# A change to a kernel

A Trainium2 kernel in raw Bass. Each change is traced through the code before it is run; then its result is given, and at the end why.

## The inputs

From the reference program:

~~~python
D_MODEL = 1024
BATCH = 1
SEQ = 256
DEPTH = 2
CTX_LEN = 256
GRID_W = 64
EPS = 1e-6
BR_WIDTH = D_MODEL // 2
N_BRANCH = 3
DA_SUB = 64
DA_VDIM = 2 * DA_SUB
DA_HEADS = BR_WIDTH // DA_VDIM
DA_QK = DA_HEADS * 2 * DA_SUB
BLOCK_Q = 128
ROPE_BASE = 10000.0
ROPE_NF = DA_SUB // 4
HY_WIDTH = BR_WIDTH
HY_SHORT = 3
HY_BANDS = 16
HY_EMB = 1 + 2 * HY_BANDS
HY_HIDDEN = 64
HY_TARGET = 1e-2
HY_FAST_DECAY = 0.3
HY_SLOW_DECAY = 1.5
HY_MIN_DECAY = math.log(HY_TARGET) / HY_SLOW_DECAY
HY_MAX_DECAY = math.log(HY_TARGET) / HY_FAST_DECAY
GM_WIDTH = BR_WIDTH
GM_GROUPS = 8
GM_CHUNK = 128
COL_K = 0
COL_V = COL_K + DA_QK
COL_Q = COL_V + BR_WIDTH
COL_GA = COL_Q + DA_QK
COL_HY = COL_GA + BR_WIDTH
COL_GB = COL_HY + 3 * HY_WIDTH
COL_GM = COL_GB + BR_WIDTH
COL_GC = COL_GM + 2 * GM_WIDTH
COL_MG = COL_GC + BR_WIDTH
COL_END = COL_MG + N_BRANCH * D_MODEL
DEPTH_2 = 1
HEAD_DIM = 64
ROPE_DIM = HEAD_DIM // 4
ROPE_THETA = 500000.0
NORM_EPS = 1e-6
ATTN_SCALE = HEAD_DIM ** -0.5
def setup_inputs(seed=0):
    out = dict(first_inputs(seed))
    for name, value in second_inputs(seed + 1).items():
        if name != "x":
            out[name + "_2"] = value
    return out
def setup_inputs(seed=0):
    import zlib
    import numpy as np
    out = dict(_drawn_inputs(seed))
    spreads = {}
    factors = {'ada_b': 2.77,
     'da_lambda': 6.628,
     'da_subln': 5.5,
     'hy_short_b': 3.892,
     'gm_ln_g': 8.0,
     'gm_ln_b': 8.0,
     'gm_bs': 3.044,
     'nsa_q_gain_2': 6.534,
     'nsa_kc_gain_2': 8.0,
     'nsa_ks_gain_2': 8.0,
     'nsa_kw_gain_2': 8.0,
     'nsa_pe_k_2': 8.0,
     'nsa_pe_v_2': 3.997,
     'moba_q_gain_2': 6.482,
     'moba_k_gain_2': 7.4,
     'g_ple_2': 3.849}
    for name, (base, spread) in spreads.items():
        noise = np.random.default_rng([zlib.crc32(name.encode()), seed]).standard_normal(out[name].shape)
        drawn = base * np.exp(spread * noise) if base else spread * noise
        out[name] = __import__('jax').numpy.asarray(drawn.astype(out[name].dtype))
    for name, factor in factors.items():
        out[name] = (out[name] * factor).astype(out[name].dtype)
    return out
~~~

## The kernel

This version passes the check below. Parts that the changes do not touch are left out, as marked.

~~~python
import math
import numpy as np
import concourse.bass as bass
from concourse import mybir
F32 = mybir.dt.float32
F32R = mybir.dt.float32r
I32 = mybir.dt.int32
ACT = mybir.ActivationFunctionType
ALU = mybir.AluOpType
AXX = mybir.AxisListType.X
P = 128
D = 1024
KT = D // P
TOK = 256
ALL = 2 * TOK
BR = 512
BT = BR // P
# ... lines 18 to 21 left out
SPLIT = 4
# ... lines 23 to 25 left out
FILL = [1] * 7 + [2], [1] * 8
# ... lines 27 to 41 left out
NCMP = 15
# ... lines 43 to 59 left out
def pi_parts():
    parts, rest = [], TWO_PI
    for _ in range(3):
        scale = 2.0 ** (8 - math.ceil(math.log2(rest)))
        part = math.floor(rest * scale) / scale
# ... lines 65 to 74 left out
        self.t, self.kind, self.l, self.j, self.n, self.use = t, kind, l, j, n, use
def plan():
    tiles, extra, uses = [], {}, 0
# ... lines 78 to 192 left out
class Kernel:
# ... lines 194 to 198 left out
    def __init__(self, nc, ins, out):
        self.nc, self.ins, self.out = nc, ins, out
        self.tiles, self.extra = plan()
        self.first = {}
        for T in self.tiles:
            self.first.setdefault((T.kind, T.l), T.t)
        self.sems, self.count, self.table, self.dry = {}, {}, {}, True
        self.memory()
        M, G = self.M, self.G
        self.pair_banks = ((M[0], M[1], M[2]), (M[3], G[2], G[3]))
# ... lines 209 to 215 stand in the diff
            assert key not in self.table, key
            self.table[key] = (sem, self.count[sem])
            return None, 1
        assert self.table[key] == (sem, self.count[sem]), key
        return self.sems[sem], 1
    def at(self, *key):
        if self.dry:
            return None, 0
        sem, value = self.table[key]
        return self.sems[sem], value
# ... lines 226 to 255 left out
    def memory(self):
        nc, sb = self.nc, self.sb
        self.G = [nc.alloc_psum_tensor(f"gemm_bank{i}", [P, 512], F32) for i in range(4)]
        self.M = [nc.alloc_psum_tensor(f"misc_bank{i}", [P, 512], F32) for i in range(4)]
        self.raw = sb("raw", [P, RAW, 1024])
        self.whi = sb("whi", [P, SPLIT, 1024], F32R)
        self.wlo = sb("wlo", [P, SPLIT, 1024], F32R)
        self.x = sb("x", [P, KT, ALL])
        at = nc.sbuf_base
        self.halves = sb("halves", [P, KT, 2 * ALL], F32R)
        self.halves_f = nc.alloc_sbuf_tensor_at("halves_f", [P, KT, 2 * ALL], F32, offset=at)
        self.hhi, self.hlo = self.halves[:, :, 0:ALL], self.halves[:, :, ALL:2 * ALL]
        at = nc.sbuf_base
        self.arena = sb("arena", [P, 24, ALL])
        self.arena_r = nc.alloc_sbuf_tensor_at("arena_r", [P, 24, ALL], F32R, offset=at)
        at = nc.sbuf_base
        self.y = sb("y", [P, 12, ALL])
        self.y_r = nc.alloc_sbuf_tensor_at("y_r", [P, 12, ALL], F32R, offset=at)
        self.tmp = sb("tmp", [P, 5, ALL])
        self.shared = sb("shared", [P, 2048])
        self.stat = sb("stat", [P, 40])
# ... lines 277 to 283 left out
        self.lam_e = [sb(f"lam_e{l}", [P, 4]) for l in range(DEPTH)]
# ... lines 285 to 324 left out
        self.cos, self.sin = self.x[:, 6, TOK:ALL], self.x[:, 7, TOK:ALL]
# ... lines 326 to 358 left out
    def three(self, out, w_hi, w_lo, r_hi, r_lo, first, last):
        mm = self.pe.matmul
        mm(out, w_lo, r_hi, start=first, stop=False)
        mm(out, w_hi, r_lo, start=False, stop=False)
        return mm(out, w_hi, r_hi, start=False, stop=last)
    def pe_feature_joined(self, T, bank, hi, lo, begun=None):
# ... lines 365 to 372 left out
    def pe_bank(self, use):
        if use >= 4:
            self.pe.wait_ge(*self.at("evac", use - 4))
        return self.G[use % 4]
# ... lines 377 to 379 left out
            self.pe.wait_ge(*self.at("tile_lo", T.t))
# ... lines 381 to 385 left out
            m.then_inc(*self.mark("tile_used", "used", T.t))
# ... lines 387 to 389 left out
            self.pe.wait_ge(*self.at("tile_lo", T.t))
# ... lines 391 to 395 left out
            m.then_inc(*self.mark("tile_used", "used", T.t))
            self.pe_next += 1
    def pe_feature(self, T, bank, hi, lo, begun=None, col=0):
# ... lines 399 to 412 left out
    def pe_tiles(self, n):
        for _ in range(n):
            self.pe_tile(self.tiles[self.pe_next])
            self.pe_next += 1
    def pe_tile(self, T):
# ... lines 418 to 424 left out
            pe.wait_ge(*self.at("tile_lo", T.t))
# ... lines 426 to 442 left out
        elif kind in ("k", "q", "hy", "gu", "gate", "esel", "zc", "head", "wout", "wout2", "pgate"):
# ... lines 444 to 447 left out
        elif kind in ("v", "gv", "vm", "vsg"):
            ntt, width = T.n // P, 280 if kind == "vsg" else 512
            order = [(i, kk) for i in range(ntt) for kk in range(2)] if j == 3 else [(i, kk) for kk in range(2) for i in range(ntt)]
            for i, kk in order:
# ... lines 452 to 454 left out
                if T.l:
                    tk = slice(i % 2 * P, (i % 2 + 1) * P)
                    h_hi, h_lo = self.hi(k, i // 2)[:, tk], self.lo(k, i // 2)[:, tk]
                else:
                    tk = slice(i * P, (i + 1) * P)
# ... lines 460 to 474 left out
        elif kind == "cmp":
            which, g = j
# ... lines 477 to 516 left out
        m.then_inc(*self.mark("tile_used", "used", T.t))
# ... lines 518 to 523 left out
        elif (l, g) in self.BESIDE:
# ... lines 525 to 543 left out
    def pe_sum(self, stage, k, n, first=None, last=None):
# ... lines 545 to 548 left out
        first, last = k == 0 if first is None else first, k == KT - 1 if last is None else last
        self.pe.wait_ge(*self.at("sq", stage, k))
        self.pe.matmul(self.sum_bank.get(stage, self.M[0])[:, 0:n], self.c["mean_all"], self.tmp[:, k % 2, 0:n], start=first, stop=last).then_inc(*self.mark("pe_sum", "summed", stage, k))
    def pe_pooled(self, stage, n):
        bank = self.sum_bank.get(stage, self.M[0])[:, 0:n]
# ... lines 554 to 581 left out
        for part in range(2):
# ... lines 583 to 606 left out
        for part in range(2):
# ... lines 608 to 624 left out
    def pe_quad(self):
        pe, n = self.pe, 0
        tiles = self.tiles[FRONT:FRONT + 4]
        for step, (i, k) in enumerate(QUAD):
            T = tiles[i]
            s, c = T.t % SPLIT, slice(k * P, (k + 1) * P)
            if k == 0:
                pe.wait_ge(*self.at("tile_lo", T.t))
                self.pe_bank(T.use)
# ... lines 634 to 636 left out
            m = self.three(self.G[T.use % 4][:, 0:T.n], self.whi[:, s, c], self.wlo[:, s, c], self.hhi[:, k, 0:T.n], self.hlo[:, k, 0:T.n], k == 0, k == KT - 1)
            if k == KT - 1:
                m.then_inc(*self.mark("tile_used", "used", T.t))
            if step in QUAD_ADA:
                self.pe_tiles(2)
            elif step == QUAD_HIDDEN:
                self.pe_hidden(0, 1)
            elif step in QUAD_TURN:
                self.pe_turn(*ASIDE[QUAD_TURN.index(step)])
        assert self.pe_next == FRONT
        self.pe_next += 4
    def rows(self, l, g):
        return self.front_rows if (l, g) in self.FRONT_GROUPS else self.late_rows
    def half(self, s):
        return slice(s * TOK, (s + 1) * TOK)
# ... lines 652 to 658 stand in the diff
            if k == 0:
                self.pe.wait_ge(*self.at("tile_lo", T.t))
                self.pe_bank(T.use)
            if k == n:
                self.pe.wait_ge(*self.at("h", 1, 0, k))
                n += 1
# ... lines 665 to 670 stand in the diff
        if side == 0:
            self.pe.wait_ge(*self.at("tile_lo", T.t))
            self.pe_bank(T.use)
# ... lines 674 to 677 left out
        if side:
            m.then_inc(*self.mark("tile_used", "used", T.t))
    def pe_cross_step(self, T, k, side):
        w, s = slice(k * P, (k + 1) * P), T.t % SPLIT
        return self.three(self.G[T.use % 4][:, self.half(side)], self.whi[:, s, w], self.wlo[:, s, w], self.hi(k, side), self.lo(k, side), k == 0, k == KT - 1)
    def pe_cross(self):
# ... lines 684 to 692 stand in the diff
        self.pe_next += 12
    def pe_first(self):
        self.pe_quad()
# ... lines 696 to 702 left out
    def units(self, l):
        parts = [(0, 0, ALL)] if l else [(0, 0, ALL), (TOK, TOK, TOK)]
        return [(part, h, i) for part in parts for h in range(HEADS) for i in range(2)]
    def pe_scores(self, l, u):
        (q_off, k_off, nkeys), h, i = self.units(l)[u]
        pe, q = self.pe, slice(q_off + i * P, q_off + (i + 1) * P)
        if u:
            pe.wait_ge(*self.at("exp", l, u - 1, 1))
        for m in range(2):
            r = slice(m * 64, (m + 1) * 64)
            mm = pe.matmul(self.M[m][:, 0:nkeys], self.Q[r, h, q], self.K[r, h, k_off:k_off + nkeys], start=True, stop=True)
        mm.then_inc(*self.mark("pe_att", "scores", l, u))
    def pe_attention(self, l):
        pe, units = self.pe, self.units(l)
# ... lines 717 to 722 left out
        for u in range(n):
# ... lines 724 to 735 left out
            pe.wait_ge(*self.at("weights", l, u))
# ... lines 737 to 740 left out
            m.then_inc(*self.mark("pe_att", "w_turned", l, u))
# ... lines 742 to 762 left out
        pe.wait_ge(*self.at("exp", l, n - 1, 1))
# ... lines 764 to 780 left out
    def pe_conv(self, l):
        pe, seqs = self.pe, 1 if l else 2
        hy, ut, freq = self.arena[:, 0:12, :], self.arena[:, 12:16, :], self.freq
# ... lines 784 to 787 left out
        for s in range(seqs):
            for t in range(2):
                b = self.M[(2 * s + t) % 4]
                for c in range(BT):
# ... lines 792 to 794 left out
        pe.wait_ge(*self.at("ut", l, 2 * seqs - 1))
        for s in range(seqs):
            if s:
                pe.wait_ge(*self.at("conv_y", l, s - 1, BT - 1))
# ... lines 799 to 805 stand in the diff
                for par in range(2):
                    pe.matmul(b[:, par * P:(par + 1) * P], freq[:, par, ch], self.idft[:, 2 * par, :], start=True, stop=False)
# ... lines 808 to 814 stand in the diff
        for t in range(ntt):
            self.pe_tiles(LN_FILL[l][t])
            if l == 0 and t == 2:
                self.pe_turn(1, 2)
            pe.wait_ge(*self.at("ln", l, t))
            if t == 0:
                pe.wait_ge(*self.landed(f"gm_ws{l}"))
                pe.wait_ge(*self.at("conv_y", l, 0 if l else 1, BT - 1))
            for j in range(BT):
                for g in range(2):
                    half = slice(g * 64, g * 64 + 64)
                    m = pe.matmul(self.M[t][half, j * P:(j + 1) * P], vt[:, t, j * P + g * 64:j * P + g * 64 + 64], self.gm_ws[:, 2 * j + g, :], start=True, stop=True, tile_position=(0, g * 64))
            m.then_inc(*self.mark("pe_gmlp", "mix", l, t))
    def pe_block1(self, l):
# ... lines 829 to 831 left out
        self.pe_tiles(1)
        self.pe_tiles(len(ROPE))
        if l == 0:
# ... lines 835 to 841 stand in the diff
            self.pe_turn(1, 3)
        self.pe_tiles(6 + (24 if l else 36))
        for o in range(KT):
# ... lines 845 to 907 left out
        tiles = ((j, 6), (j, 7), (8 + j, 12 + j))
# ... lines 909 to 933 left out
        pe, mm, bank, n = self.pe, self.pe.matmul, self.pair_banks[p % 2][0], i + 1
# ... lines 935 to 1041 left out
        self.pe_next = 0
# ... lines 1043 to 1054 left out
    def act_hi(self):
        t, act = self.act_next, self.act
        if t < len(self.tiles) and self.tiles[t].kind != "ada":
            act.wait_ge(*self.raw_landed(t))
            if t >= FRONT + SPLIT:
                held = t - SPLIT
                while held > FRONT + SPLIT and self.tiles[held].kind == "ada":
                    held -= SPLIT
                act.wait_ge(*self.at("used", held))
            act.activation(self.whi[:, t % SPLIT, :], self.raw_tile(t), ACT.Copy).then_inc(*self.mark("tile_hi", "tile_hi", t))
        self.act_next += 1
    def act_tiles(self, n, split=True):
        for _ in range(n):
            if split:
                self.act_hi()
            self.act_tile(self.tiles[self.act_done])
            self.act_done += 1
    def act_tile(self, T):
# ... lines 1073 to 1090 left out
        elif kind in ("k", "q", "zc"):
# ... lines 1092 to 1094 left out
        elif kind in ("v", "gv", "vm", "vsg"):
# ... lines 1096 to 1115 left out
        elif kind == "gate":
# ... lines 1117 to 1122 left out
            act.activation(self.arena_r[:, slot, 0:n], th, ACT.Copy, scale=0.5).then_inc(*self.mark("act_gate", "gate_hi", l, j))
        elif kind == "esel":
            act.wait_ge(*self.at("used", T.t))
            act.activation(self.kept(j), b[:, 0:n], ACT.Tanh, scale=0.5).then_inc(*self.mark("act_evac", "evac", T.use))
        elif kind == "sel":
            act.wait_ge(*self.at("used", T.t))
            act.wait_ge(*self.at("evac", T.use - 2))
            e = T.use % 4
            act.activation(self.tmp[:, e % 2, 0:n], self.M[e][:, 0:n], ACT.Tanh, scale=0.5).then_inc(*self.mark("act_sel", "sel_tanh", T.use))
# ... lines 1132 to 1135 left out
        elif kind == "wout":
            act.wait_ge(*self.at("used", T.t))
# ... lines 1138 to 1143 left out
        elif kind == "head":
            act.wait_ge(*self.at("used", T.t))
            if j >= 2:
                act.wait_ge(*self.at("head_ms", j - 2))
            act.activation(self.Z[:, self.SLOTS[j], :], b[:, 0:TOK], ACT.Identity, bias=self.c["zero"], scale=self.c["head_gain"][:, j:j + 1]).then_inc(*self.mark("act_head", "head_z", j))
            act.activation(self.tmp[:, 0, (j % 2) * TOK:(j % 2 + 1) * TOK], b[:, 0:TOK], ACT.Square).then_inc(*self.mark("act_evac", "evac", T.use))
            self.also("head_zsq", j)
        elif kind == "cmp" and j[1] == 3:
            act.wait_ge(*self.at("used", T.t))
            act.activation(self.cmp_rows, b[0:2 * NCMP, 0:256], ACT.Tanh, scale=0.5)
            act.activation(self.cmp_lin, b[0:2 * NCMP, 0:256], ACT.Copy).then_inc(*self.mark("act_evac", "evac", T.use))
        elif kind == "bgate":
            act.wait_ge(*self.at("used", T.t))
            act.activation(self.bsel[j], self.G[j % 2][:, 0:TOK], ACT.Tanh, scale=0.5).then_inc(*self.mark("act_evac", "evac", T.use))
        elif kind == "up" and j[1] == 1:
            for o in range(2):
                k = 2 * j[0] + o
                act.wait_ge(*self.at("up_sum", k))
                act.activation(self.hi(k, 0), self.acc2[:, k, :], ACT.Copy, scale=0.5).then_inc(*self.mark("act_half", "up_hi", k))
        elif kind == "wout2":
# ... lines 1164 to 1167 left out
            act.activation(self.hi(j, 1), self.x[:, j, 0:TOK], ACT.Copy, scale=self.c["g_ffn"][:, j:j + 1]).then_inc(*self.mark("act_half", "hn_hi", "g_ffn", j))
        elif kind == "ffg":
# ... lines 1170 to 1173 left out
            act.wait_ge(*self.at("used", T.t))
            act.activation(self.tmp[:, 3 + T.use % 2, 0:TOK], self.M[T.use % 4][:, TOK:ALL], ACT.Copy).then_inc(*self.mark("act_ffn", "ffg_low", j))
            act.wait_ge(*self.at("ffn_g", j))
            act.activation(self.tmp[:, T.use % 2, TOK:ALL], self.tmp[:, T.use % 2, 0:TOK], ACT.Tanh, scale=0.5).then_inc(*self.mark("act_ffn", "ffn_tanh", j))
        elif kind == "ffu":
            th = self.tmp[:, T.use % 2, TOK:ALL]
            act.wait_ge(*self.at("used", T.t))
            act.activation(self.tmp[:, 3 + T.use % 2, TOK:ALL], b[:, TOK:ALL], ACT.Copy).then_inc(*self.mark("act_ffn", "ffu_low", j))
            act.wait_ge(*self.at("ffn_mul", j))
            act.activation(self.ah[:, j, :], th, ACT.Copy, scale=0.5).then_inc(*self.mark("act_ffn", "ffn_hi", j))
        elif kind == "pgate":
            act.wait_ge(*self.at("evac", T.use))
            act.activation(self.y[:, j, 0:TOK], self.y[:, j, 0:TOK], ACT.Tanh, scale=0.5).then_inc(*self.mark("act_ple", "ple_tanh", j))
    def act_beside(self, l, g):
        T = next(T for T in self.tiles if T.kind == "ada" and T.l == l and T.j == (g, 3))
        self.act.wait_ge(*self.at("used", T.t))
# ... lines 1190 to 1193 left out
    def act_down_low(self, i):
        if i >= 2:
            self.act.wait_ge(*self.at("down_r", self.DORDER[i - 2]))
        self.act.activation(self.tmp[:, 3 + i % 2, TOK:ALL], self.out_banks[self.DORDER[i]][:, TOK:ALL], ACT.Copy).then_inc(*self.mark("act_down", "down_low", i))
    def act_merged(self, l, k, n):
        self.act.activation(self.mh[:, k, 0:n], self.y[:, k, 0:n], ACT.Copy, scale=0.5).then_inc(*self.mark("act_half", "merged_hi", l, k))
    def kept(self, k):
        return self.arena[:, k if k < KT else k + 8, TOK:ALL]
    def act_hidden(self, l, s):
        self.act.wait_ge(*self.at("hid_arg", l, s))
        self.act.activation(self.hid(l), self.tmp[0:64, 3, TOK:ALL], ACT.Sin).then_inc(*self.mark("act_filter", "hid", l, s))
    def act_tap_sq(self, l):
        act, (taps, sq, _) = self.act, self.tap_rows(l)
        act.wait_ge(*self.at("taps", l))
        for n in range(4):
            act.activation(sq[:, n, :], taps[:, n, :], ACT.Square).then_inc(*self.mark("act_filter", "tap_sq", l, n))
    def act_tap_root(self, l):
        self.act.wait_ge(*self.at("tap_norm", l))
        self.act.activation(self.hy_rs[:], self.M[l][:, 0:BT], ACT.Sqrt, bias=self.c["zero"]).then_inc(*self.mark("act_filter", "tap_root", l))
    def act_kern(self, l, part):
        self.act.wait_ge(*self.at("spec_mm", l, 2 * part + 1))
        self.act.activation(self.odd[:, part, :], self.spec_bank(l, 2 * part + 1)[:, :], ACT.Copy).then_inc(*self.mark("act_filter", "kern_odd", l, part))
# ... lines 1216 to 1230 left out
        self.act_tiles(8, split=False)
# ... lines 1232 to 1234 left out
        self.act_tiles(1, split=False)
# ... lines 1236 to 1240 left out
        for part in range(2):
# ... lines 1242 to 1244 left out
    def act_exps(self, l, u):
        nkeys, c = self.units(l)[u][0][2], 10 * (u % 2)
        self.act.wait_ge(*self.at("maxima", l, u))
        for m in range(2):
            self.act.activation(self.tmp[:, m, 0:nkeys], self.M[m][:, 0:nkeys], ACT.Exp, bias=self.stat[:, c + 2 + m:c + 3 + m], scale=0.125, accum_out=self.stat[:, c + 4 + m:c + 5 + m]).then_inc(*self.mark("act_exp", "exp", l, u, m))
    def act_attention(self, l):
        act, units = self.act, self.units(l)
# ... lines 1252 to 1254 left out
        for u in range(n):
# ... lines 1256 to 1261 left out
            act.wait_ge(*self.at("w_turned", l, u))
# ... lines 1263 to 1265 left out
            if l:
                self.act_tiles(FILL[1][u])
            elif u % 2:
                self.act_tiles(1, split=False)
# ... lines 1270 to 1279 left out
        act.activation(self.tmp[:, 2, 0:P], self.M[0][:, 0:P], ACT.Sqrt, bias=self.c["eps"]).then_inc(*self.mark("act_att", "head_root", l))
    def act_conv(self, l):
        act, seqs = self.act, 1 if l else 2
        self.act_tiles(2)
        for i in range(2 * seqs):
# ... lines 1285 to 1301 stand in the diff
        act, ntt = self.act, 2 if l else 4
        moments, roots = self.ln_moments(ntt)
        if l == 0:
            self.act_hi()
        act.wait_ge(*self.at("ln_var", l, ntt - 1))
        act.activation(roots, moments[:, :, 1], ACT.Sqrt, bias=self.c["eps"]).then_inc(*self.mark("act_gmlp", "ln_root", l))
        for t in range(ntt - 1):
            self.act_tiles(LN_FILL[l][t])
        if l == 0:
            self.act_tiles(1, split=False)
        self.act_tiles(LN_FILL[l][-1] - (l == 0))
    def act_h(self):
        for k in range(KT):
            if k == KT // 2:
                self.act_tiles(8, split=False)
# ... lines 1317 to 1320 left out
            self.act.activation(self.hhi[:, k, :], t, ACT.Copy).then_inc(*self.mark("act_half", "h_hi", 0, k))
# ... lines 1322 to 1324 left out
        for l in range(DEPTH):
            self.act.wait_ge(*self.at("lam_sum", l))
            self.act.activation(self.lam_e[l][:, 0:2], self.lam_e[l][:, 0:2], ACT.Exp).then_inc(*self.mark("act_mod", "lam_exp", l))
# ... lines 1328 to 1346 left out
    def act_cross_root(self, stage, s):
        self.act.activation(self.tmp[:, 2, self.half(s)], self.M[0][:, self.half(s)], ACT.Sqrt, bias=self.c["eps"]).then_inc(*self.mark("act_root", "root", stage, s))
    def act_cross_h(self, s):
        for k in range(KT):
            self.act.wait_ge(*self.at("h_sum", 1, s, k))
            self.act.activation(self.hi(k, s), self.tmp[:, (0, 1, 3, 4)[k % 4], self.half(s)], ACT.Identity, bias=self.mods[1][:, k, s:s + 1]).then_inc(*self.mark("act_half", "h_hi", 1, s, k))
            if s == 0 and k == 3:
                self.act_beside(*CROSS_ADA)
    def act_cross(self):
# ... lines 1356 to 1374 left out
        self.act_tiles(4, split=False)
# ... lines 1376 to 1378 left out
    def act_block1(self, l):
        act, n = self.act, TOK if l else ALL
        if l:
            self.act_tiles(1, split=False)
# ... lines 1383 to 1386 left out
            self.act_first()
            self.act_tiles(4)
        if l == 0:
# ... lines 1390 to 1409 stand in the diff
            if l == 0 and o == 6:
                self.act_tap_sq(1)
        if l == 0:
# ... lines 1413 to 1418 left out
    def act_pair(self, which, z):
        act = self.act
        for g in range(2):
# ... lines 1422 to 1427 stand in the diff
        use = self.extra["turn", which]
        self.act.wait_ge(*self.at("cmp_turned", which))
        hid, to = self.G[use % 4][:, 0:4 * NCMP].rearrange("p (o n) -> p o n", o=2), self.cmp_hid[:]
        if which == "v":
            hid, to = hid.unsqueeze(2).broadcast_to([P, 2, 4, 2 * NCMP]), self.cmp_every
        self.act.activation(to, hid, ACT.Copy, scale=0.5).then_inc(*self.mark("act_evac", "evac", use))
        self.also("hid2", which)
# ... lines 1435 to 1441 left out
    def act_pair_exps(self, p):
        i, j = divmod(p, 4)
        act, st = self.act, self.pair_stat[p % 2]
        for ab in range(2):
            act.wait_ge(*self.at("maxima2", p, ab))
            for kind in range(3):
                c = 3 * ab + kind
                m = act.activation(self.E[:, ab, kind, 0:P * (i + 1)], self.score(p, ab, kind), ACT.Exp, bias=st[:, c:c + 1], scale=self.factor[:, i, j, ab, kind:kind + 1], accum_out=st[:, 6 + c:7 + c])
# ... lines 1450 to 1454 left out
    def act_block2(self):
        act, b, kc, kc_r = self.act, self.M[1], self.kc_t[:, 0, 0:NCMP], self.kc_t[:, 1, 0:NCMP]
        self.act_root(("res", 1), TOK)
        self.act_hn("g_mix")
        act.activation(self.mask[:, 0:P], self.ident, ACT.Copy, scale=0.0)
        act.activation(self.mask[:, P:2 * P], self.c["causal"], ACT.Copy).then_inc(*self.mark("act_half", "mask"))
# ... lines 1461 to 1470 stand in the diff
        act.activation(kc, b[:, 0:NCMP], ACT.Copy)
        act.activation(kc_r, b[:, 0:NCMP], ACT.Square).then_inc(*self.mark("act_cmp", "kc_sq"))
        self.act_tiles(4 + 2)
# ... lines 1474 to 1478 left out
        act.activation(self.hr, self.M[0][0:32, 0:TOK], ACT.Sqrt, bias=self.c["eps"][0:32, :])
        act.activation(kc_r, b[:, 0:NCMP], ACT.Sqrt, bias=self.c["eps"]).then_inc(*self.mark("act_head", "hr_root"))
# ... lines 1481 to 1503 left out
        act.wait_ge(*self.at("used", self.act_done - 1))
        for i in range(2):
            self.act_down_low(i)
        for i, o in enumerate(self.DORDER):
# ... lines 1508 to 1510 left out
            act.activation(self.hi(o, 0), self.x[:, o, 0:TOK], ACT.Copy, scale=self.c["g_ple"][:, o:o + 1]).then_inc(*self.mark("act_half", "hn_hi", "g_ple", o))
# ... lines 1512 to 1516 left out
    def scalar_program(self):
# ... lines 1518 to 1523 left out
        act.activation(self.cond_w[:], self.cond, ACT.Tanh, scale=0.5).then_inc(*self.mark("act_mod", "cond_tanh"))
# ... lines 1525 to 1529 left out
    def own(self, ins):
        self.dve_steps += 1
        ins.then_inc(*self.mark("dve_own", "own", self.dve_steps))
        self.dve.wait_ge(*self.at("own", self.dve_steps))
    def dve_rstd(self, stage, n):
        self.dve.wait_ge(*self.at("root", stage))
        self.dve.reciprocal(self.tmp[:, 2, 0:n], self.tmp[:, 2, 0:n]).then_inc(*self.mark("dve_rstd", "rstd", stage))
        self.dve.wait_ge(*self.at("rstd", stage))
    def dve_lo(self):
        t, dve = self.dve_next, self.dve
        if t < len(self.tiles) and self.tiles[t].kind != "ada":
            dve.wait_ge(*self.at("tile_hi", t))
            dve.tensor_tensor(self.wlo[:, t % SPLIT, :], self.raw_tile(t), self.whi[:, t % SPLIT, :].bitcast(F32), ALU.subtract).then_inc(*self.mark("tile_lo", "tile_lo", t))
        self.dve_next += 1
    def dve_tiles(self, n, split=True):
        for _ in range(n):
            if split:
                self.dve_lo()
            self.dve_tile(self.tiles[self.dve_done])
            self.dve_done += 1
    def dve_tile(self, T):
# ... lines 1551 to 1578 left out
        elif kind == "term" and l and 4 * j[0] + j[1] < KEPT_SEL:
            dve.wait_ge(*self.at("used", T.t))
# ... lines 1581 to 1594 left out
        elif kind == "up":
            pair, br = j
            dve.wait_ge(*self.at("used", T.t))
            for o in range(2):
                k = 2 * pair + o
                dst = self.tmp[:, o, 0:TOK] if br else self.acc2[:, k, :]
                dve.scalar_tensor_tensor(dst, self.bsel[br * 8 + k], 1.0, self.G[(T.use + o) % 4][:, 0:TOK], ALU.add, ALU.mult).then_inc(*self.mark("dve_evac", "evac", T.use + o))
# ... lines 1602 to 1608 left out
        elif kind == "wout2":
            dve.wait_ge(*self.at("used", T.t))
# ... lines 1611 to 1631 left out
        elif kind == "pgate":
            if j == 0:
                self.dve_rstd("g_ple", TOK)
            dve.wait_ge(*self.at("used", T.t))
# ... lines 1636 to 1656 left out
        bank = self.turn_bank(l, g) if aside else self.G[self.extra["ada", l, g] % 4]
# ... lines 1658 to 1698 left out
    def dve_tap_rs(self, l):
        self.dve.wait_ge(*self.at("tap_root", l))
        self.dve.reciprocal(self.hy_rs[:], self.hy_rs[:]).then_inc(*self.mark("dve_filter", "hy_rs", l))
# ... lines 1702 to 1708 left out
        for part, k in enumerate((self.kre, self.kim)):
# ... lines 1710 to 1726 left out
    def dve_normed(self, a, b):
        for k in range(a, b):
            self.dve.tensor_tensor(self.arena[:, 12 + k, :], self.x[:, k, :], self.tmp[:, 2, :], ALU.mult).then_inc(*self.mark("dve_x", "normed", k))
# ... lines 1730 to 1740 left out
        self.dve_tiles(FRONT, split=False)
# ... lines 1742 to 1744 left out
    def dve_lambdas(self):
        v = self.dve
        for l in range(DEPTH):
# ... lines 1748 to 1750 left out
            v.tensor_scalar(e[:, 3:4], e[:, 2:3], -(0.8 - 0.6 * math.exp(-0.3 * l)), None, ALU.add).then_inc(*self.mark("dve_mod", "lam", l))
    def dve_first(self):
        self.dve_tiles(2, split=False)
# ... lines 1754 to 1761 left out
    def dve_trig(self, i, part):
        v, arg, k = self.dve, self.tmp[:, 3, 0:TOK], self.tmp[:, 4, 0:TOK]
        if part == 0:
            v.wait_ge(*(self.at("trig", 0) if i else self.landed("pos")))
            self.own(v.tensor_copy(k, self.pos[:]))
            self.own(v.tensor_scalar(arg, k, self.c["inv_freq"], None, ALU.mult))
            self.dve_turns(arg, k, 4096.0)
        else:
            self.dve_sine(arg, k, shift=0.0 if i else math.pi / 2).then_inc(*self.mark("dve_filter", "trig_arg", i))
# ... lines 1771 to 1779 left out
    def dve_maxima(self, l, u):
        v, nkeys, c, st = self.dve, self.units(l)[u][0][2], 10 * (u % 2), self.stat
        v.wait_ge(*self.at("scores", l, u))
# ... lines 1783 to 1788 stand in the diff
        v.wait_ge(*self.at("lam", l))
# ... lines 1790 to 1809 stand in the diff
            elif u:
                self.dve_tiles(2, split=False)
                self.dve_tiles(1)
# ... lines 1813 to 1816 left out
        if l == 0:
            self.dve_tiles(2, split=False)
# ... lines 1819 to 1825 left out
        v.reciprocal(r, r).then_inc(*self.mark("dve_att", "head_r", l))
        self.dve_tiles(1)
        for h in range(HEADS):
            yh = self.y[:, h, 0:nt]
            v.wait_ge(*self.at("head_spread", l, h))
            v.scalar_tensor_tensor(yh, yh, self.subg[l][:], self.M[1 + h % 2][:, 0:nt], ALU.mult, ALU.mult).then_inc(*self.mark("dve_att", "head_out", l, h))
    def dve_conv(self, l):
        v, seqs = self.dve, 1 if l else 2
        n = seqs * TOK
        hy, freq, t = self.arena[:, 0:12, :], self.freq, self.tmp[:, 0:2, :]
        yre, yim = hy[:, 8:10, :], hy[:, 10:12, :]
        v.wait_ge(*self.at("evac", self.tiles[self.first["hy", l] + 11].use))
# ... lines 1838 to 1843 stand in the diff
                v.wait_ge(*self.at("inv", l, s - 1, BT - 1))
            for part in range(2):
                even, odd = self.M[2 * part][:, :], self.odd[:, part, :]
# ... lines 1847 to 1853 left out
                m.then_inc(*self.mark("dve_conv", "split", l, s, part))
# ... lines 1855 to 1857 left out
            v.wait_ge(*self.at("split", l, s, 0))
            v.tensor_tensor(yre, re, self.kre, ALU.mult)
            v.wait_ge(*self.at("split", l, s, 1))
# ... lines 1861 to 1873 left out
            for c in range(BT):
                yb = self.y[:, 4 + c, o]
                v.wait_ge(*self.at("inv", l, s, c))
                v.wait_ge(*self.at("biased", l, c))
# ... lines 1878 to 1887 left out
    def dve_gmlp(self, l):
        v, st, ntt, early = self.dve, self.stat, 2 if l else 4, 1 if l else 2
# ... lines 1890 to 1917 left out
    def dve_lambda(self, l):
# ... lines 1919 to 1923 left out
        v.tensor_scalar(self.subg[l][:], self.c[f"subln{l}"], 0.2 + 0.6 * math.exp(-0.3 * l), None, ALU.mult).then_inc(*self.mark("dve_mod", "lam_sum", l))
# ... lines 1925 to 1931 left out
    def dve_mod_half(self, part):
# ... lines 1933 to 1935 left out
        bias = self.c["ada_b0"][:, 0:16].rearrange("p (a k) -> p a k", a=2)[:, :, half].unsqueeze(3).broadcast_to([P, 2, 4, 2])
# ... lines 1937 to 1958 left out
    def dve_h_lo(self, k):
        v = self.dve
        v.wait_ge(*self.at("h_hi", 0, k))
        v.tensor_tensor(self.hlo[:, k, :], self.tmp[:, (0, 1, 3, 4)[k % 4], :], self.hhi[:, k, :].bitcast(F32), ALU.subtract).then_inc(*self.mark("dve_half", "h", 0, k))
# ... lines 1963 to 2000 left out
    def dve_cross_rstd(self, stage, s):
        r = self.tmp[:, 2, self.half(s)]
        self.dve.wait_ge(*self.at("root", stage, s))
        self.dve.reciprocal(r, r).then_inc(*self.mark("dve_rstd", "rstd", stage, s))
# ... lines 2005 to 2037 left out
    def dve_block1(self, l):
        v, n = self.dve, TOK if l else ALL
        if l:
            self.dve_tiles(10, split=False)
# ... lines 2042 to 2051 left out
                self.dve_turned(*CROSS_ADA)
                self.dve_mod_gate(1)
            self.dve_tiles(1)
        if l == 0:
# ... lines 2056 to 2076 stand in the diff
                self.dve_taps(1)
                self.dve_tap_sd(1)
                self.dve_mod(1)
# ... lines 2080 to 2088 left out
    def dve_compress(self, which):
        v, pe_t = self.dve, self.c[f"pe_{which}"]
        v.wait_ge(*self.at("cmp_pair", which))
        for g in range(2):
            for half in range(2):
                jj = slice(8 * half, 8 * half + 8)
                blocks = self.cmp_pair[:, g, 8 * half:8 * half + 8 * NCMP].rearrange("p (n b) -> p b n", b=8)
                m = v.tensor_tensor(self.cmp_X[:, jj, g * NCMP:(g + 1) * NCMP], blocks, pe_t[:, jj].unsqueeze(2).broadcast_to([P, 8, NCMP]), ALU.add)
        m.then_inc(*self.mark("dve_cmp", "cmp_x", which))
        v.wait_ge(*self.at("cmp_hi", which))
        v.scalar_tensor_tensor(self.cmp_xl[:], self.cmp_X, 1.0, self.cmp_xh[:].bitcast(F32), ALU.mult, ALU.subtract).then_inc(*self.mark("dve_cmp", "cmp_lo", which))
# ... lines 2100 to 2110 left out
    def dve_cmp_scores(self):
        v, E, top = self.dve, self.Ec, self.cmp_stat[:, 0, :]
        by_row = E.rearrange("p (i h) n -> p i h n", i=2)
        scale = self.factor[:, :, :, :, 3].rearrange("p i j a -> p i (j a)").unsqueeze(3).broadcast_to([P, 2, 8, NCMP])
        v.wait_ge(*self.at("cmp_scores"))
        v.tensor_tensor(by_row, self.M[1][:, 0:16 * NCMP].rearrange("p (i h n) -> p i h n", i=2, h=8), scale, ALU.mult).then_inc(*self.mark("dve_cmp", "cmp_read"))
# ... lines 2117 to 2124 left out
    def dve_pair_maxima(self, p):
        i, j = divmod(p, 4)
        v, st = self.dve, self.pair_stat[p % 2]
        causal = self.mask[:, P - P * i:2 * P]
        v.wait_ge(*self.at("scores2", p))
        for ab, order in enumerate((((0, 2), (1, 2), (0, 0), (0, 1)), ((1, 0), (1, 1))) if i else [[(ab, kind) for kind in range(3)] for ab in range(2)]):
# ... lines 2131 to 2135 left out
            v.scalar_tensor_tensor(b, b, -1.0, self.factor[:, i, j, ab, 0:3], ALU.mult, ALU.mult).then_inc(*self.mark("dve_att", "maxima2", p, ab))
    def dve_pair_weights(self, p):
        i, j = divmod(p, 4)
        v, st, nk = self.dve, self.pair_stat[p % 2], P * (i + 1)
# ... lines 2140 to 2144 left out
        for ab in range(2):
            e = self.E[:, ab, :, 0:nk]
            v.tensor_tensor(e, e, w[:, 3 * ab:3 * ab + 3].unsqueeze(2).broadcast_to([P, 3, nk]), ALU.mult).then_inc(*self.mark("dve_att", "w2", p, ab))
    def dve_pair_values(self, p):
# ... lines 2149 to 2151 left out
        v.tensor_copy(self.Y[:, :, j, i * P:(i + 1) * P], self.pair_banks[p % 2][0][:, 0:2 * P].rearrange("p (r q) -> p r q", r=2)).then_inc(*self.mark("dve_att", "y_pair", p))
# ... lines 2153 to 2166 left out
        v.wait_ge(*self.at("gates2"))
    def dve_block2(self):
        v, kc, kc_r, b = self.dve, self.kc_t[:, 0, 0:NCMP], self.kc_t[:, 1, 0:NCMP], self.M[1]
# ... lines 2170 to 2178 stand in the diff
        own = self.c["cmp_own"].rearrange("p (a h) -> p a h", a=2)
        for r in range(2):
            m = v.tensor_tensor(self.vc_blocks[:, r, :, :], every, own[:, r, :].unsqueeze(2).broadcast_to([8 * NCMP, 4, 64]), ALU.mult)
# ... lines 2182 to 2185 left out
        v.reciprocal(self.hr, self.hr).then_inc(*self.mark("dve_head", "hr"))
        self.own(v.reciprocal(kc_r, kc_r))
# ... lines 2188 to 2196 left out
        v.tensor_tensor(kc, kc, self.cos[:, 31::16], ALU.mult)
        self.own(v.tensor_tensor(rot, rot, self.sin[:, 31::16], ALU.mult))
# ... lines 2199 to 2224 left out
        v.reciprocal(total, total)
# ... lines 2226 to 2242 left out
        self.dve_tiles(2 * FT)
        self.dve_ffn_lo(FT - 1)
        v.wait_ge(*self.at("ple_hi"))
# ... lines 2246 to 2253 stand in the diff
                    v.wait_ge(*self.at("dacc", self.DORDER[i - 2]))
                t = self.tmp[:, 3 + i % 2, 0:TOK]
                v.wait_ge(*self.at("down_low", i))
# ... lines 2257 to 2259 left out
            if i >= 2:
                self.dve_half("g_ple", self.DORDER[i - 2], 0)
        self.dve_half("g_ple", self.DORDER[-1], 0)
# ... lines 2263 to 2287 left out
    def gpsimd_program(self):
        pool, ins = self.pool, self.ins
        for l in range(DEPTH):
# ... lines 2291 to 2297 left out
            pool.wait_ge(*self.at("conv_y", l, 0 if l else 1, BT - 1))
# ... lines 2299 to 2315 left out
    def sync_program(self):
# ... lines 2317 to 2320 left out
        for t in [*range(first), *range(FRONT, second), *range(first, FRONT), *range(second, len(self.tiles))]:
            if first <= t < FRONT:
                sp.wait_ge(*self.at("used", t - LANDINGS))
            elif t >= second:
                sp.wait_ge(*self.at("used" if self.tiles[t - RAW].kind == "ada" else "tile_lo", t - RAW))
# ... lines 2326 to 2360 left out
    tiles = []
# ... lines 2362 to 2433 left out
    tiles.append(np.stack(ups, axis=1).reshape(8, P, 1024))
# ... lines 2435 to 2437 left out
    tiles.append(np.stack([g, u], axis=1).reshape(2 * FT, P, D))
# ... lines 2439 to 2505 left out
        packed, at = np.zeros((P, sum(c for _, _, c in parts)), f), 0
# ... lines 2507 to 2522 left out
~~~

## The check

Each version is built for the chip and then run in the instruction-level simulator with its race detector on. The run must end, and the outputs must be finite and agree with the reference within bounds. A version can fail by a data race, a semaphore race, a deadlock, NaN or inf, wrong values, a read of memory that it has not written, or a refusal by the build. The simulator fills memory that was never written with NaN and refuses most reads of bytes that still belong to an earlier tile.

## Change 1, to the kernel above

~~~diff
--- before.py
+++ after.py
@@ -209,7 +209,7 @@
         up, gate = self.tiles[self.first["ffu", 2]].use, self.tiles[self.first["pgate", 2]].use
         self.sum_bank = {"g_ffn": self.M[(up + 2) % 4], "g_ple": self.G[(gate + 3) % 4]}
         last = (gate + 3) % 4
-        self.DORDER = [last, 4, 5, 6, 7] + [o for o in range(4) if o != last]
+        self.DORDER = [4, last, 5, 6, 7] + [o for o in range(4) if o != last]
     def mark(self, sem, *key):
         self.count[sem] = self.count.get(sem, 0) + 1
         if self.dry:
@@ -652,7 +652,7 @@
     def pe_cross_sum(self, s, k):
         self.pe.wait_ge(*self.at("sq", ("res", 0, s), k))
         self.pe.matmul(self.M[0][:, self.half(s)], self.c["mean_all"], self.tmp[:, k % 2, self.half(s)], start=(k == 0), stop=(k == KT - 1)).then_inc(*self.mark("pe_sum", "summed", ("res", 0, s), k))
-    def pe_cross_queries(self, tiles):
+    def pe_cross_queries(self, tiles, last_ada):
         n = 0
         for step, (i, k) in enumerate(QUAD):
             T = tiles[i]
@@ -665,6 +665,8 @@
             m = self.pe_cross_step(T, k, 0)
             if k == KT - 1:
                 m.then_inc(*self.mark("tile_used", "used", T.t))
+            if step == 5:
+                self.pe_tile(last_ada)
             if step in CROSS_SUMS:
                 self.pe_cross_sum(1, CROSS_SUMS.index(step))
     def pe_cross_keys(self, T, side, lead):
@@ -684,9 +686,9 @@
         queries, moving, keys = (self.tiles[self.pe_next + 4 * i:self.pe_next + 4 * i + 4] for i in range(3))
         for k in range(KT):
             self.pe_cross_sum(0, k)
-        for T in moving:
+        for T in moving[:3]:
             self.pe_tile(T)
-        self.pe_cross_queries(queries)
+        self.pe_cross_queries(queries, moving[3])
         for i, side in CROSS_KEYS:
             self.pe_cross_keys(keys[i], side, (i, side) == (0, 1))
         self.pe_turn(*CROSS_ADA)
@@ -799,7 +801,9 @@
             for part in range(2):
                 for par in (1, 0):
                     pe.matmul(self.M[2 * part + par][:, :], self.dft[:, par, part * P:(part + 1) * P], ut[:, 2 * s + par, :], start=True, stop=True).then_inc(*self.mark("pe_conv", "fwd", l, s, part, par))
-            self.pe_tiles(4 if l else 2)
+            self.pe_tiles(5 if l else 2)
+            if s + 1 < seqs:
+                self.pe_rows(self.tiles[self.pe_next], 0, 4)
             pe.wait_ge(*self.at("spec", l, s))
             for c in range(BT):
                 b, ch = self.M[c], slice(c * P, (c + 1) * P)
@@ -808,7 +812,19 @@
                     m = pe.matmul(b[:, par * P:(par + 1) * P], freq[:, 2 + par, ch], self.idft[:, 2 * par + 1, :], start=False, stop=True)
                 m.then_inc(*self.mark("pe_conv", "inv", l, s, c))
             if s + 1 < seqs:
-                self.pe_tiles(1)
+                self.pe_rows(self.tiles[self.pe_next], 4, 8)
+    def pe_rows(self, T, a, b):
+        s = T.t % SPLIT
+        if a == 0:
+            self.pe.wait_ge(*self.at("tile_lo", T.t))
+        for kk, i in [(kk, i) for kk in range(2) for i in range(4)][a:b]:
+            k, c, tk = 2 * T.j + kk, slice(kk * 512, kk * 512 + 512), slice(i * P, (i + 1) * P)
+            if k == 0:
+                self.pe_bank(T.use + i)
+            m = self.three(self.G[(T.use + i) % 4][:, :], self.hhi[:, k, tk], self.hlo[:, k, tk], self.whi[:, s, c], self.wlo[:, s, c], k == 0, k == KT - 1)
+        if b == 8:
+            m.then_inc(*self.mark("tile_used", "used", T.t))
+            self.pe_next += 1
     def pe_gmlp(self, l):
         pe, ntt = self.pe, 2 if l else 4
         vt = self.arena[:, 20:24, :]
@@ -835,7 +851,7 @@
             self.pe_tiles(1)
         self.pe_attention(l)
         self.pe_conv(l)
-        self.pe_tiles(4 if l else 1)
+        self.pe_tiles(3 if l else 1)
         self.pe_gmlp(l)
         self.pe_tiles(2)
         if l == 0:
@@ -1285,17 +1301,19 @@
             act.wait_ge(*self.at("u_turned", l, i))
             act.activation(self.arena[:, 12 + i, :], self.M[i][:, :], ACT.Copy).then_inc(*self.mark("act_conv", "ut", l, i))
         self.act_tiles(1)
-        for c in range(BT):
-            act.activation(self.y[:, 4 + c, 0:seqs * TOK], self.arena[:, 4 + c, 0:seqs * TOK], ACT.Identity, bias=self.c["zero"], scale=self.c[f"hy_bias{l}"][:, c:c + 1]).then_inc(*self.mark("act_conv", "biased", l, c))
+        self.act_hi()
         for s in range(seqs):
             for part in range(2):
                 act.wait_ge(*self.at("fwd", l, s, part, 1))
                 if s:
                     act.wait_ge(*self.at("split", l, s - 1, part))
                 act.activation(self.odd[:, part, :], self.M[2 * part + 1][:, :], ACT.Copy).then_inc(*self.mark("act_conv", "odd", l, s, part))
+            if s == 0:
+                for c in range(BT):
+                    act.activation(self.y[:, 4 + c, 0:seqs * TOK], self.arena[:, 4 + c, 0:seqs * TOK], ACT.Identity, bias=self.c["zero"], scale=self.c[f"hy_bias{l}"][:, c:c + 1]).then_inc(*self.mark("act_conv", "biased", l, c))
             self.act_tiles(4 if l else 2)
-            if s + 1 < seqs:
-                self.act_tiles(1)
+            if l or s + 1 < seqs:
+                self.act_tiles(1, split=False)
     def ln_moments(self, ntt):
         return self.stat[:, 20:20 + 2 * ntt].rearrange("p (t v) -> p t v", v=2), self.stat[:, 28:28 + ntt]
     def act_gmlp(self, l):
@@ -1390,20 +1408,18 @@
             self.act_tiles(1)
         self.act_attention(l)
         self.act_conv(l)
-        self.act_tiles(4 if l else 1)
+        self.act_tiles(3 if l else 1)
         self.act_gmlp(l)
         act.wait_ge(*self.at("gm_y", l, 1 if l else 3))
-        if l:
-            for i, n_tiles in enumerate((16, 8)):
-                self.act_tiles(n_tiles)
-                act.wait_ge(*self.at("trig_arg", i))
-                act.activation((self.cos, self.sin)[i], self.tmp[:, 3, 0:TOK], ACT.Sin).then_inc(*self.mark("act_filter", "trig", i))
-        self.act_tiles(8 if l else 44)
+        self.act_tiles(32 if l else 44)
         act.wait_ge(*self.at("evac", self.tiles[self.act_done - 1].use))
         self.act_merged(l, KT - 1, n)
         for o in range(KT):
-            if o == 5 - 4 * l:
+            if o == 5:
                 act.activation(self.stat[:, 38:39], self.c["eps"], ACT.Sqrt, bias=self.c["zero"])
+            if l and o in (2, 4):
+                act.wait_ge(*self.at("trig_arg", o // 2 - 1))
+                act.activation((self.cos, self.sin)[o // 2 - 1], self.tmp[:, 3, 0:TOK], ACT.Sin).then_inc(*self.mark("act_filter", "trig", o // 2 - 1))
             self.act_tiles(3 if l == 0 and o in WOUT_ADA else 1)
             if l == 0 and o in (1, 3):
                 self.act_hidden(1, o // 2)
@@ -1422,6 +1438,8 @@
             for par in range(2):
                 m = act.activation(self.cmp_pair[par * 64:par * 64 + 64, g, :], self.Z[g * 64:g * 64 + 64, z, par::2], ACT.Copy)
         m.then_inc(*self.mark("act_cmp", "cmp_pair", which))
+    def act_pair_round(self, which):
+        act = self.act
         act.wait_ge(*self.at("cmp_x", which))
         act.activation(self.cmp_xh[:], self.cmp_X, ACT.Copy).then_inc(*self.mark("act_cmp", "cmp_hi", which))
     def act_cmp_turn(self, which):
@@ -1461,10 +1479,15 @@
         self.act_tiles(2)
         act.wait_ge(*self.at("evac", self.tiles[self.act_done - 1].use))
         self.act_pair("k", 4)
-        self.act_tiles(3 + 4)
+        self.act_pair_round("k")
+        self.act_tiles(3 + 3)
+        self.act_tiles(1, split=False)
+        self.act_hi()
         act.wait_ge(*self.at("used", self.tiles[self.act_done - 1].t))
+        self.act_tiles(1)
         self.act_pair("v", 5)
-        self.act_tiles(2)
+        self.act_tiles(1)
+        self.act_pair_round("v")
         self.act_cmp_turn("k")
         self.act_tiles(1)
         act.wait_ge(*self.at("kc_mm"))
@@ -1783,6 +1806,16 @@
         v.tensor_reduce(st[:, c:c + 1], self.M[0][:, 0:nkeys], AXX, ALU.max, negate=True)
         self.own(v.tensor_reduce(st[:, c + 1:c + 2], self.M[1][:, 0:nkeys], AXX, ALU.max, negate=True))
         v.tensor_scalar(st[:, c + 2:c + 4], st[:, c:c + 2], 0.125, None, ALU.mult).then_inc(*self.mark("dve_att", "maxima", l, u))
+    def dve_weights(self, l, u):
+        v, st, units = self.dve, self.stat, self.units(l)
+        nkeys, c = units[u][0][2], 10 * (u % 2)
+        v.wait_ge(*self.at("exp", l, u, 1))
+        self.own(v.reciprocal(st[:, c + 6:c + 8], st[:, c + 4:c + 6]))
+        v.tensor_tensor(st[:, c + 7:c + 8], st[:, c + 7:c + 8], self.lam_e[l][:, 3:4], ALU.mult)
+        self.own(v.tensor_scalar(self.tmp[:, 0, 0:nkeys], self.tmp[:, 0, 0:nkeys], st[:, c + 6:c + 7], None, ALU.mult))
+        if u:
+            v.wait_ge(*self.at("w_turned", l, u - 1))
+        v.scalar_tensor_tensor(self.tmp[:, 2, 0:nkeys], self.tmp[:, 1, 0:nkeys], st[:, c + 7:c + 8], self.tmp[:, 0, 0:nkeys], ALU.mult, ALU.add).then_inc(*self.mark("dve_att", "weights", l, u))
     def dve_attention(self, l):
         v, st, units = self.dve, self.stat, self.units(l)
         n = len(units)
@@ -1790,20 +1823,17 @@
         self.dve_maxima(l, 0)
         self.dve_tiles(1)
         for u in range(n):
-            nkeys, c = units[u][0][2], 10 * (u % 2)
-            v.wait_ge(*self.at("exp", l, u, 1))
-            self.own(v.reciprocal(st[:, c + 6:c + 8], st[:, c + 4:c + 6]))
-            v.tensor_tensor(st[:, c + 7:c + 8], st[:, c + 7:c + 8], self.lam_e[l][:, 3:4], ALU.mult)
-            self.own(v.tensor_scalar(self.tmp[:, 0, 0:nkeys], self.tmp[:, 0, 0:nkeys], st[:, c + 6:c + 7], None, ALU.mult))
-            if u:
-                v.wait_ge(*self.at("w_turned", l, u - 1))
-            v.scalar_tensor_tensor(self.tmp[:, 2, 0:nkeys], self.tmp[:, 1, 0:nkeys], st[:, c + 7:c + 8], self.tmp[:, 0, 0:nkeys], ALU.mult, ALU.add).then_inc(*self.mark("dve_att", "weights", l, u))
+            if u == 0 or l == 0:
+                self.dve_weights(l, u)
             if l:
                 self.dve_tiles(FILL[0][u])
             if u + 1 < n:
                 self.dve_maxima(l, u + 1)
             if l:
-                self.dve_tiles(FILL[1][u])
+                self.dve_lo()
+                if u + 1 < n:
+                    self.dve_weights(l, u + 1)
+                self.dve_tiles(1, split=False)
             elif u % 2:
                 self.dve_lo()
                 self.dve_lo()
@@ -1838,6 +1868,7 @@
         for c in range(BT):
             v.tensor_tensor(hy[:, 4 + c, 0:n], hy[:, 4 + c, 0:n], hy[:, 8 + c, 0:n], ALU.mult).then_inc(*self.mark("dve_conv", "x1v", l, c))
         self.dve_tiles(2)
+        self.dve_lo()
         v.wait_ge(*self.at("kern", l, 1))
         for s in range(seqs):
             if s:
@@ -2056,21 +2087,21 @@
             self.dve_tiles(1)
         self.dve_attention(l)
         self.dve_conv(l)
-        self.dve_tiles(4 if l else 1)
+        self.dve_tiles(1, split=False)
+        if l:
+            self.dve_tiles(3)
         self.dve_gmlp(l)
         self.dve_tiles(2)
         if l == 0:
             self.dve_turned(1, 3)
-        if l:
-            for n_tiles, i, part in ((8, 0, 0), (2, 0, 1), (8, 1, 0), (2, 1, 1)):
-                self.dve_tiles(n_tiles)
-                self.dve_trig(i, part)
-        self.dve_tiles(10 if l else 42)
+        self.dve_tiles(30 if l else 42)
         self.dve_merged(l, KT - 1, n)
         for o in range(KT):
             self.dve_tiles(3 if l == 0 and o in WOUT_ADA else 1)
             if l == 0 and o in (0, 2):
                 self.dve_hidden(1, o // 2)
+            elif l and o < 4:
+                self.dve_trig(o // 2, o % 2)
             if l == 0 and o == 4:
                 self.dve_turned(1, 5)
             if l == 0 and o == 5:
@@ -2170,9 +2201,9 @@
         self.dve_hn("g_mix")
         self.dve_tiles(2)
         self.dve_compress("k")
-        self.dve_tiles(3 + 4)
+        self.dve_tiles(3 + 4 + 1)
         self.dve_compress("v")
-        self.dve_tiles(2 + 1 + 4 + 2 + 1 + 2)
+        self.dve_tiles(1 + 1 + 4 + 2 + 1 + 2)
         v.memset(self.kc_blocks[:], 0.0).then_inc(*self.mark("dve_cmp", "kc_zero"))
         v.wait_ge(*self.at("vc_mm"))
         every = b[0:8 * NCMP, P:P + 64].unsqueeze(1).broadcast_to([8 * NCMP, 4, 64])
@@ -2246,8 +2277,9 @@
         v.scalar_tensor_tensor(self.pl, self.ple, 1.0, self.ph.bitcast(F32), ALU.mult, ALU.subtract).then_inc(*self.mark("dve_half", "ple_lo"))
         self.dve_tiles(FT)
         v.wait_ge(*self.at("used", self.dve_done - 1))
-        self.dve_tiles(1)
         for i in range(KT + 1):
+            if i == 4:
+                self.dve_tiles(1)
             if i < KT:
                 o = self.DORDER[i]
                 if i >= 2:
~~~

### Trace

1. The hunks in order.
 - `DORDER` goes from `[last, 4, ...]` to `[4, last, ...]`. It orders the final drain of the `out_banks`; `last` also names the bank of the `g_ple` sum.
 - `pe_cross_queries` takes `last_ada` and runs it after step 5.
 - `pe_conv`: 5 tiles for l=1. For l=0 one tile is cut into `pe_rows` 0..4 and 4..8, touching G banks and whi/wlo.
 - `pe_block1`: 4 to 3 tiles.
 - `act_conv`: an early `act_hi`, and the `biased` writes move behind `odd`. Tile counts change.
 - `act_block1`: trig moves into the wout loop (tmp[3], cos, sin).
 - `act_pair` splits off `act_pair_round`; `act_block2` gets new counts.
 - `dve_weights` becomes a function, called one unit ahead for l=1 (stat, tmp 0..2).
 - `dve_conv` and `dve_block1` get new counts, and trig moves.
 - `dve_block2`: one tile moves past `compress("v")`, and one moves into the drain loop at i == 4.

2. Cross. `moving[:3]` then `last_ada` makes four, and `pe_next += 12` still counts 4+4+4. Marks come from a dry pass over the same code, so `tile_used` values follow PE issue order, and the skill's tensor page has matmuls completing in order. `act_beside` waits `used` by T.t, looked up in the table. Could step 5 deadlock? The ada tile needs only its landing and inputs; its weights were needed earlier before. Nothing printed opposes it.

3. `pe_conv`, l=0. Before: 2 tiles, spec wait, inv, 1 tile, for s=0. Now: 2 tiles, rows 0..4, spec wait, inv, rows 4..8. `(kk, i)` for a=0 gives kk=0, i=0..3, and the second call gives kk=1. With T.j=0, k=0 calls `pe_bank(T.use + i)` for all four banks. With T.j=3, kk=1 gives k=7 and stop. `self.hhi[:, k, tk]` with `i*P` matches the l=0 branch. `used` is marked once, at b == 8. Another group opening between the halves would clear bits only in its own bank, and inv goes to M while the rows use G. The halves do not meet.
 Is the tile split in time? ACT makes an extra `act_hi`, and its later tile is `split=False`; DVE adds `dve_lo` and later uses `dve_tiles(1, split=False)`. Hi and lo totals are unchanged.

4. `pe_conv`, l=1. PE: 5 + 3 = 8, formerly 4 + 4. ACT: hi once, 4, 1 without split, 3; hi total 1+4+3 = 8, done total 8. DVE: one lo early, later one done without split, then 3. The balance holds. The fifth PE tile before `spec` needs its lo; the early `dve_lo` ahead of the loop advances the split by one, which matches it.
 `biased` after `odd`: DVE waits `biased` per c before touching y, and ACT reads arena 4..7. Whether DVE rewrites those rows in between: x1v multiplies `hy[:, 4+c]` before `kern`, and the order of `biased` against that write lies in lines left out. Moving it later on the same ACT queue cannot place it before a write it previously followed; yre/yim use rows 8..11. No printed writer touches rows 4..7 after.

5. Attention, l=1. `FILL[1]` is eight ones, so `dve_lo` plus `dve_tiles(1, split=False)` gives the same count. For u=0: weights 0, FILL[0], maxima 1, lo, weights 1, tile. u=7: no weights 8. Each u from 0 to 7 has weights exactly once. The new early weights(u+1) waits `exp(l,u+1,1)` and then `w_turned(u)`; the latter needs weights(u), already issued. Scores u+1 need exp(u), already done. tmp[2] is protected by the `w_turned` wait. ACT's order of exps against the fill tile is left out, but the fill tile's lo precedes weights(u+1), so PE can serve that ACT tile. The cycle does not close.

6. Trig. DVE at o=0 (part 0), o=1 (part 1, `trig_arg` 0), o=2 (waits `trig` 0), o=3 (`trig_arg` 1). ACT waits `trig_arg` 0 before tile o=2 and `trig_arg` 1 before o=4. DVE's tile 2 is ahead of its wait on `trig` 0; ACT issues trig 0 before its own tile 2. No cycle. `cos` lies in `x[:, 6, TOK:ALL]`, while the l=1 residual uses 0:TOK. tmp[3] and tmp[4] users inside wout are not printed. DVE total: 30 against 8+2+8+2+10 = 30. ACT: 32 against 16+8+8 = 32.

7. Compression. ACT: 6 + 1 + 1 + 1 = 9, formerly 7 + 2. Splits: 6 + hi + 1 + 1 = 9. DVE: 8 before `compress("v")`, then 11, formerly 7 and 12. `cmp_x` v needs `cmp_pair` v, which ACT issues before its ninth tile, and DVE's `cmp_hi` wait follows. ACT's ninth tile needs its lo, which DVE issues before the compress, since splits run ahead of done tiles. No fault shows.

8. The drain. `self.sum_bank = {..., "g_ple": self.G[(gate + 3) % 4]}` with `last = (gate + 3) % 4`: the sum's bank is G[last]. `DORDER` covers 0..7, eight outputs for eight banks, with `last` in 0..3 and 4..7 apart; so down output `last` most plausibly lives in G[last]. The definition of `out_banks` is left out.
 Old trip i=0: ACT `down_low` reads bank `last`, DVE reads its 0:TOK half, the residual follows, then its square. `pe_sum` waits that square's `sq` and writes G[last]. That chain carries the order: the bank is drained first.
 New trip i=0: o=4. Taking k as the output number, the first sum, with start, waits `self.at("sq", stage, k)` for k=4 only. ACT's `down_low` 1 is issued ahead of its loop, so ACT's reading of G[last] is ordered. DVE's read of the lower half of G[last] comes at i=1, behind `down_low` 1. Does sq(4) imply it? The square of x[4] depends on trip 0's result, not on trip 1. So PE may write `[:, 0:n]` of G[last] while DVE reads it or before it does. The PSUM page makes a TensorE write against a VectorE read of one bank and quadrant a collision. Any additional PE wait would be in a left-out line.

9. A second effect of the same line. `pe_sum` reads `self.tmp[:, k % 2, 0:n]`, k being, if the left-out caller passes it so, the output number. If last is 3, the old order 3,4,5,6,7,0,1,2 alternates slots. The new order 4,3,5,6,... would then put 3 and 5 side by side in slot 1. A square guarded by the sum two places back would overwrite slot 1 before sum 3 has read it. The guard is left out, so this only adds weight.

10. `dve_tiles(1)` at i == 4: DVE now makes that tile's lo later. PE and ACT would have to reach trips 0..3 without it. If PE ran that tile before the g_ple sums, the sums would be delayed, but DVE's trips wait on `down_low` and `dacc`. Whether ACT's squares wait on `summed` is left out; a stall is possible but not shown.

11. Weighing: the tile counts all balance, and the moved attention, trig and conv work is closed by its waits. The swap of `DORDER` removes the only visible order between DVE's read of G[last] and the first `g_ple` sum. That would be met as an unordered access. The forecast is a data race in the final drain, with a hidden PE wait as the main doubt.

Verdict before the run: it fails with a data race (chance of passing: 30 in 100).

### Result

The version passed the check.

## Why change 1 passed

A near version failed with a data race:

~~~text
PsumBankConflict: PSUM bank conflict (core 0): PE WRITE(gemm_bank1) and the earlier Activation READ(gemm_bank1) both use PSUM bank 1, partitions 0-31, and nothing orders them: the earlier instruction is Activation instruction #178 and engine PE is only synchronized with Activation instructions through #177.
Prior Instruction I-9211 : ACT Activation wait:S[tile_used]>=58 out=[dt.float32@arena_set+8704:[[12288, 128], [1, 512]]] in=[dt.float32@gemm_bank1_set:[[512, 128], [1, 512]], 0, 1, 0] func=ActivationFunctionType.Gelu  update:S[act_evac]++1
[cut]
~~~

From that version to this one:

~~~diff
--- before.py
+++ after.py
@@ -820,4 +820,6 @@
         for kk, i in [(kk, i) for kk in range(2) for i in range(4)][a:b]:
             k, c, tk = 2 * T.j + kk, slice(kk * 512, kk * 512 + 512), slice(i * P, (i + 1) * P)
+            if k == 0:
+                self.pe_bank(T.use + i)
             m = self.three(self.G[(T.use + i) % 4][:, :], self.hhi[:, k, tk], self.hlo[:, k, tk], self.whi[:, s, c], self.wlo[:, s, c], k == 0, k == KT - 1)
         if b == 8:
~~~

The place that the near version shows can break is the hand-split tile. `pe_rows(self.tiles[self.pe_next], 0, 4)` opens groups in all four G banks, outside `pe_tile`. Each first matmul overwrites a bank whose previous result some engine must already have read. The line in `pe_rows` that orders this for all four banks is `self.pe_bank(T.use + i)` under `if k == 0:`. It waits for `self.at("evac", use - 4)`, the evacuation of the same bank's previous use.

The near version differs only by lacking those two lines. Its message names a PE write and an Activation read of `gemm_bank1`. The reader is a Gelu evacuation with `update:S[act_evac]++1`, #178, while PE was synchronized only through #177: one Activation instruction short. The wait on `tile_lo` did not supply the missing order, and the wait on `spec` comes only after the first call of `pe_rows`. PE makes the wait once per bank. With j = 0 the first call runs kk = 0 for i = 0..3 with k = 0, so all four waits are made. The second call runs k = 1 and continues groups PE already owns.

The deciding rule, that accesses of one bank by two engines need an order, is in the message and in the Trainium skill's PSUM page. In the kernel before the change this tile went through `pe_tile`; its wait there is not printed.

On a chip. No chip run of this version is shown, and a pass in the simulator leaves that open.

The trace in hindsight. The forecast was wrong at step 8. It said the first `g_ple` sum "waits `self.at("sq", stage, k)` for k=4 only", though the caller of `pe_sum`, lines 545 to 548 at the head of `pe_sum` itself, and `out_banks` are not printed. An unseen absence of a wait was treated as a fault. The pass shows no unordered pair on those banks in the simulator; which line orders them is not printed.

Step 9 took k for the output number and generalised from one value. On that reading, for last = 3 the old order 3,4,5,6,7,0,1,2 alternates slots. For last = 0 or 2 the old order already begins with two even outputs, and for last = 1 it has 0 next to 2. But `pe_block2` passes `pe_sum` the trip number, not the output number, so the slots alternate for every `DORDER`, and lost alternation was no evidence.

Step 3 saw that "k=0 calls `pe_bank(T.use + i)` for all four banks" but never tied it to the read it holds back, then closed on "The halves do not meet", a different question. The stall suspected in step 10 did not occur. Its premise, that the moved `dve_tiles(1)` makes "that tile's lo later", does not follow either: `dve_lo` splits the tile at `dve_next`, while `dve_tile` finishes the one at `dve_done`, and step 7 itself says that splits run ahead of done tiles. The tile counts of steps 4, 6 and 7 recount correctly.

To carry over. When a tile is taken out of the common tile routine and issued in parts, check that the first matmul into each PSUM bank still waits for that bank's previous evacuation. Do not count a wait as missing when the lines that could hold it are not printed.
